# A change to a kernel

A Trainium2 kernel in raw Bass. Each change is traced through the code before it is run; then its result is given, and at the end why.

## The inputs

From the reference program:

~~~python
D_MODEL = 1024
BATCH = 1
SEQ = 256
DEPTH = 1
N_MEM = 256
DA_HEADS = 4
DA_HEAD_DIM = 64
DA_V_DIM = 2 * DA_HEAD_DIM
DA_WIDTH = DA_HEADS * 2 * DA_HEAD_DIM
ROPE_THETA = 10000.0
Q_BLOCK = 128
SSM_WIDTH = 512
SSM_GROUP = 16
SSM_GROUPS = SSM_WIDTH // SSM_GROUP
SSM_STATE = 64
X_HEADS = 4
X_HEAD_DIM = D_MODEL // X_HEADS
N_EXPERTS = 32
TOP_K = 4
D_FF = D_MODEL
SWIGLU_LIMIT = 7.0
SWIGLU_ALPHA = 1.702
MOE_BLOCK = 256
EPS = 1e-6
IN_WIDTH = 3 * DA_WIDTH + SSM_WIDTH + 2 * D_MODEL
IN_SPLITS = (DA_WIDTH, 2 * DA_WIDTH, 3 * DA_WIDTH, 3 * DA_WIDTH + SSM_WIDTH, 3 * DA_WIDTH + SSM_WIDTH + D_MODEL)
kernel_name = 'hybrid_diffattn_s5_moe_encoder_layer'
~~~

The reference program's inputs, by name, type and shape:

~~~text
x: float32 [1, 256, 1024]
mem: float32 [1, 256, 1024]
norm_mix_g: float32 [1, 1024]
w_in: float32 [1, 1024, 4096]
lambda_q1: float32 [1, 64]
lambda_k1: float32 [1, 64]
lambda_q2: float32 [1, 64]
lambda_k2: float32 [1, 64]
subln_g: float32 [1, 128]
ssm_a_re: float32 [1, 2, 32, 64]
ssm_a_im: float32 [1, 2, 32, 64]
ssm_log_dt: float32 [1, 2, 32]
ssm_b_re: float32 [1, 2, 32, 64, 16]
ssm_b_im: float32 [1, 2, 32, 64, 16]
ssm_c_re: float32 [1, 2, 32, 16, 64]
ssm_c_im: float32 [1, 2, 32, 16, 64]
ssm_d: float32 [1, 512]
w_glu: float32 [1, 512, 1024]
w_branch_attn: float32 [1, 512, 1024]
w_branch_ssm: float32 [1, 512, 1024]
w_mix_out: float32 [1, 1024, 1024]
norm_cross_g: float32 [1, 1024]
norm_mem_g: float32 [1, 1024]
w_xq: float32 [1, 1024, 1024]
w_xkv: float32 [1, 1024, 2048]
w_xo: float32 [1, 1024, 1024]
norm_ffn_g: float32 [1, 1024]
w_router: float32 [1, 1024, 32]
b_router: float32 [1, 32]
w_e1: float32 [1, 32, 1024, 2048]
b_e1: float32 [1, 32, 2048]
w_e2: float32 [1, 32, 1024, 1024]
b_e2: float32 [1, 32, 1024]
norm_final_g: float32 [1024]
~~~

## The kernel

This version passes the check below. Parts that the changes do not touch are left out, as marked.

~~~python
from contextlib import ExitStack
import concourse.bass as bass
from concourse import mybir
F32 = mybir.dt.float32
I32 = mybir.dt.int32
ALU = mybir.AluOpType
ACT = mybir.ActivationFunctionType
AX = mybir.AxisListType
P = 128
D = 1024
L = 256
KD = D // P
NT = L // P
HEADS = 4
DH = 64
WA = 512
G, NS, HG = 32, 64, 16
TC = 8
NC = L // TC
NE, TOPK = 32, 4
# ... lines 21 to 40 left out
C_END = C_TRI + NE
# ... lines 42 to 58 left out
def build(nc, T, out):
    ctx = ExitStack()
    with ctx:
# ... lines 62 to 65 left out
        ring = sb("ring", 8 * 2048 + 8 * 1024)
# ... lines 67 to 82 left out
        y4 = ring[:, 11264:12288].rearrange("p (t a h) -> p t a h", t=TC, a=8)
# ... lines 84 to 90 left out
        h3 = hres[:, :].rearrange("p (t n) -> p t n", t=NT)
        hnt = sb("hnt", KD * L)
        hnT = hnt[:, :].rearrange("p (k l) -> p k l", k=KD)
        a1 = sb("a1", 2048)
        a2 = sb("a2", 2048)
        t1, t2, t3 = sb("t1", 2048), sb("t2", 2048), sb("t3", 2048)
        gaT = a1[:, :].rearrange("p (k l) -> p k l", k=KD)
        gsT = a2[:, :].rearrange("p (k l) -> p k l", k=KD)
        pw = a1[0:G, :].rearrange("p (c t m) -> p c t m", c=2, t=TC)
        xn = a2[:, :].rearrange("p (t n) -> p t n", t=NT)
        usb = a2[:, 0:1024].rearrange("p (t n) -> p t n", t=NT)
        u4 = a2[:, 1024:2048].rearrange("p (t n) -> p t n", t=TC)
        u5 = a2[:, 0:1024].rearrange("p (a t h) -> p a t h", a=8, t=TC)
        qn = t1[:, 0:1024].rearrange("p (t n) -> p t n", t=NT)
        kn = t1[:, 1024:2048].rearrange("p (t n) -> p t n", t=NT)
        vn = t2[:, 0:1024].rearrange("p (t n) -> p t n", t=NT)
        qT = t2[:, 1024:2048].rearrange("p (h l) -> p h l", h=HEADS)
        kT0 = t3[:, 0:1024].rearrange("p (h l) -> p h l", h=HEADS)
# ... lines 109 to 117 stand in the diff
        taps = t1[:, 1024:2048].rearrange("p (a n) -> p a n", a=8)
        uT_ = sb("uT_", 1024)
        uT = uT_[:, :].rearrange("p (a n) -> p a n", a=8)
        ct_ = sb("ct_", 1024)
        ct = ct_[:, :].rearrange("p (c j n) -> p c j n", c=2, j=4)
        wi_ = sb("wi_", 1024)
        wpow = wi_[:, 0:512].rearrange("p (c t g) -> p c t g", c=2, t=TC)
        ipow = wi_[:, 512:1024].rearrange("p (c t g) -> p c t g", c=2, t=TC)
        oT = wi_[:, :].rearrange("p (h l) -> p h l", h=HEADS)
        yT = ct_[:, :].rearrange("p (j l) -> p j l", j=4)
        osT = uT_[:, :].rearrange("p (j l) -> p j l", j=4)
        graw = ring[0:4 * KD, 16384:16384 + P]
        gains = sb("gains", 4 * KD)
        st = sb("st", 64)
# ... lines 132 to 135 left out
        pt = [ctx.enter_context(nc.psum_tensor(f"pt{i}", [P, 1024], F32)) for i in range(4)]
        PA, PB, PC, PD = range(4)
        taps_dram = nc.dram_tensor("taps_dram", [G, HG, 272], F32, kind="Internal").ap()
        s_con = sem("const_loaded"); s_x = sem("x_loaded"); s_gain = sem("gains_loaded"); s_small = sem("s5_small_loaded")
        s_braw = sem("b_loaded"); s_craw = sem("c_loaded"); s_lamb = sem("lambda_loaded"); s_mem = sem("mem_loaded")
        s_u4 = sem("u4_regrouped"); s_tapw = sem("taps_written"); s_tap0 = sem("lag0_taps_written"); s_toep = sem("toeplitz_loaded")
        s_rt = sem("router_loaded"); s_b1 = sem("expert_bias_loaded"); s_gf = sem("final_gain_loaded")
        s_out = sem("out_written"); s_dskip = sem("d_loaded")
# ... lines 144 to 150 stand in the diff
            tokv""".split()
        S = {n: sem(n) for n in names}
        s_w1 = [sem(f"w1_chunk{k}_loaded") for k in range(KD)]
        s_w2 = [sem(f"w2_pair{k}_loaded") for k in range(KD // 2)]
# ... lines 155 to 171 left out
        def slab_done(eng, name):
            eng.wait_ge(s_used, SLAB_END[name])
        w1_dram = T["w_e1"].rearrange("a e (k p) n -> (a e) k p n", p=P)
        w2_dram = T["w_e2"].rearrange("a e (k p) n -> (a e) p k n", p=P)
        def load_w1(eng, e, k):
            src = w1_dram[0, k] if e is None else w1_dram[bass.ds(e, 1), k].rearrange("a p n -> p (a n)")
            eng.dma_start(w1[:, k, :], src).then_inc(s_w1[k], 16)
        def load_w2(eng, e, kk):
            if e is None:
                src = w2_dram[0, :, 2 * kk:2 * kk + 2, :]
            else:
                src = w2_dram[bass.ds(e, 1), :, 2 * kk:2 * kk + 2, :].rearrange("a p k n -> p (a k) n")
            eng.dma_start(w2[:, 2 * kk:2 * kk + 2, :], src).then_inc(s_w2[kk], 16)
# ... lines 185 to 188 left out
        xT = part(512, 512).rearrange("p (c n s) -> p c n s", c=4, n=2)
# ... lines 190 to 202 left out
        lg = part(6272, NT * NE).rearrange("p (t e) -> p t e", t=NT)
# ... lines 204 to 209 left out
        gT = stage[0:NE, 6656:6656 + L]
        wr = uT_[:, 0:KD * NE].rearrange("p (k e) -> p k e", k=KD)
# ... lines 212 to 218 stand in the diff
        be1 = t3
        gffn = wi_[:, :]
        be2 = t2[0:NE, 0:D]
        brt = t1[:, 1024:1024 + NE]
        @block.sync
        def _(sp):
            sp.dma_start(h3, T["x"].rearrange("a (t p) n -> p (a t) n", p=P)).then_inc(s_x, 16)
            sp.dma_start(con[:, :], T["consts"]).then_inc(s_con, 16)
            for i, n in enumerate(("norm_mix_g", "norm_mem_g", "norm_cross_g", "norm_ffn_g")):
                sp.dma_start(graw[i * KD:(i + 1) * KD], T[n].rearrange("a (k p) -> (a k) p", p=P)).then_inc(s_gain, 16)
            pre = [(load_w1, k) for k in range(KD)] + [(load_w2, k) for k in range(KD // 2)]
            for i, (slab, w, r, c) in enumerate(SLOT_USES):
                if i >= STAGE:
                    sp.wait_ge(s_used, i - STAGE + 1)
                src = T[w][0, r:r + WA, c:c + WA].rearrange("(k p) n -> p k n", p=P)
                sp.dma_start(slot[i % STAGE], src).then_inc(s_slot[i % STAGE], 16)
# ... lines 235 to 241 left out
            def refill(it, e):
                for k in range(KD):
                    sp.wait_ge(m_w1u, KD * (it - 1) + k + 1)
                    load_w1(sp, e, k)
                for kk in range(KD // 2):
                    sp.wait_ge(m_w2u, (KD // 2) * (it - 1) + kk + 1)
# ... lines 248 to 256 left out
            sp.dma_start(out.rearrange("a (t p) n -> p (a t) n", p=P), h3).then_inc(s_out, 16)
            sp.wait_ge(s_out, 16)
        @block.gpsimd
        def _(pool):
            steps = [0]
            def link(ins):
                steps[0] += 1
                ins.then_inc(s_p, 1)
                pool.wait_ge(s_p, steps[0])
# ... lines 266 to 268 left out
            pool.dma_start(are, T["ssm_a_re"].rearrange("a d g p -> g (a d) p")).then_inc(s_small, 16)
            pool.dma_start(aim, T["ssm_a_im"].rearrange("a d g p -> g (a d) p")).then_inc(s_small, 16)
# ... lines 271 to 273 left out
            for c, n in enumerate(("ssm_c_re", "ssm_c_im")):
                for d in range(2):
                    dst = craw[:, c, :, d * NS:(d + 1) * NS]
                    src = T[n][0, d].rearrange("(j a) h p -> (a h) j p", j=4)
                    pool.dma_start(dst, src).then_inc(s_craw, 16)
            for c, n in enumerate(("ssm_b_re", "ssm_b_im")):
                for d in range(2):
                    pool.dma_start(braw[d * NS:(d + 1) * NS, c], T[n][0, d].rearrange("g p h -> p g h")).then_inc(s_braw, 16)
            for i, n in enumerate(("lambda_q1", "lambda_k1", "lambda_q2", "lambda_k2")):
                pool.dma_start(lamb[:, i * DH:(i + 1) * DH], T[n].broadcast_to([P, DH])).then_inc(s_lamb, 16)
            pool.dma_start(st[:, 32:33], T["subln_g"].rearrange("a p -> p a"), allow_slow_non_contiguous=True).then_inc(s_dskip, 16)
            pool.dma_start(st[:, 36:40], T["ssm_d"].rearrange("a (j p) -> p (a j)", p=P),
                           allow_slow_non_contiguous=True).then_inc(s_dskip, 16)
            pool.wait_ge(S["taba"], 1)
            pool.wait_ge(S["cta"], 1)
            cr = ct[:, 0].rearrange("p j (a h) -> p (j a) h", h=HG)
            cn = ct[:, 1].rearrange("p j (a h) -> p (j a) h", h=HG)
            for t in range(TC):
                lr = wpow[:, 0, t, :].unsqueeze(2).to_broadcast([P, G, HG])
                li = wpow[:, 1, t, :].unsqueeze(2).to_broadcast([P, G, HG])
                link(pool.tensor_tensor(tmp_p, cr, lr, ALU.mult))
                link(pool.tensor_tensor(s5w[:, 0, :, t, :], cn, li, ALU.mult))
                link(pool.tensor_tensor(s5w[:, 0, :, t, :], tmp_p, s5w[:, 0, :, t, :], ALU.add))
                link(pool.tensor_tensor(tmp_p, cr, li, ALU.mult))
                link(pool.tensor_tensor(s5w[:, 1, :, t, :], cn, lr, ALU.mult))
                last = pool.tensor_tensor(s5w[:, 1, :, t, :], s5w[:, 1, :, t, :], tmp_p, ALU.subtract)
# ... lines 300 to 305 stand in the diff
            pool.wait_ge(s_tapw, 8 * 16)
# ... lines 307 to 314 stand in the diff
            pool.wait_ge(S["xop"], 2)
            pool.dma_start(brt, T["b_router"].broadcast_to([P, NE])).then_inc(s_rt, 16)
            link(pool.memset(t3[:, :], 0.0))
            pool.dma_start(t3[0:NE, :], T["b_e1"].rearrange("a e n -> (a e) n")).then_inc(s_b1, 16)
            pool.dma_start(be2, T["b_e2"].rearrange("a e n -> (a e) n")).then_inc(s_b1, 16)
            pool.dma_start(gfin, T["norm_final_g"].rearrange("(a n) -> a n", a=1).broadcast_to([P, D])).then_inc(s_gf, 16)
            pool.wait_ge(s_gf, 32)
            pool.wait_ge(S["tokp"], 8)
            for t in range(NT):
                pool.tensor_tensor(xn[:, t], xn[:, t], gffn, ALU.mult).then_inc(S["hn3"], 1)
        @block.tensor
        def _(pe):
            readers = [[], [], [], []]
            slots_used = [0]
            def take(u, *who):
                for name, n in readers[u]:
                    pe.wait_ge(S[name], n)
                readers[u] = list(who)
            def turn(dst, src):
                n = src.shape[0]
                return pe.transpose(dst, src, ident[0:n, 0:n])
            def weights(slab):
                got = []
                while slots_used[0] < len(SLOT_USES) and SLOT_USES[slots_used[0]][0] == SLAB_NO[slab]:
                    i = slots_used[0]
                    pe.wait_ge(s_slot[i % STAGE], 16 * (i // STAGE + 1))
                    got.append(slot[i % STAGE])
                    slots_used[0] += 1
                return got
            def natural(slab, u, xT, *who):
                ws = weights(slab)
                take(u, *who)
                for t in range(NT):
                    for k in range(4 * len(ws)):
                        last = pe.matmul(pt[u][:, 512 * t:512 * t + 512], xT[:, k, t * P:(t + 1) * P],
                                         ws[k // 4][:, k % 4, :], start=(k == 0), stop=(k == 4 * len(ws) - 1))
                        if t == NT - 1 and k % 4 == 3:
                            last.then_inc(s_used, 1)
            def flipped(slab, u, xT, *who):
                ws = weights(slab)
                take(u, *who)
                for m in range(4):
                    for k in range(4 * len(ws)):
                        last = pe.matmul(pt[u][:, L * m:L * m + L], ws[k // 4][:, k % 4, m * P:(m + 1) * P], xT[:, k, :],
# ... lines 359 to 378 stand in the diff
            pe.wait_ge(S["tabsrc"], 1)
            take(PC, ("taba", 1))
            for c in range(2):
                for t in range(TC):
                    turn(pt[PC][:, (c * TC + t) * G:(c * TC + t + 1) * G], pw[:, c, t, :])
            for c in range(2):
                last = turn(pt[PC][:, 512 + c * G:512 + (c + 1) * G], prep[:, 4096 + c * P:4096 + (c + 1) * P])
            last.then_inc(S["tabp"], 1)
# ... lines 387 to 391 left out
            last.then_inc(S["ctp"], 1)
            natural("k", PA, hnT, ("rope", 2))
            natural("v", PB, hnT, ("vev", 1))
            pe.wait_ge(S["u4r"], 1)
# ... lines 396 to 398 left out
            last.then_inc(S["utp"], 1)
# ... lines 400 to 407 left out
            def scores(h):
# ... lines 409 to 414 left out
                last.then_inc(S["scp"], 1)
            def turn_probs(h):
                pe.wait_ge(S["pwv"], h + 1)
# ... lines 418 to 421 left out
                last.then_inc(S["wtp"], 1)
            def values(h):
                pe.wait_ge(S["wta"], h + 1)
# ... lines 425 to 432 left out
            pe.wait_ge(S["vev"], 1)
# ... lines 434 to 446 left out
            pe.wait_ge(S["bspl"], 1)
# ... lines 448 to 472 left out
            for i, (u, read) in enumerate(((PB, "zka"), (PD, "zkv"))):
                take(u, (read, 1))
                for a in range(4 * i, 4 * i + 4):
                    for j in range(4):
# ... lines 477 to 488 stand in the diff
                for a in range(4 * i, 4 * i + 4):
                    for c in range(2):
# ... lines 491 to 535 stand in the diff
                take(u, ("xmx", i + 1), ("xex", 4 * (i + 1)))
                for hh in range(2):
                    for t in range(NT):
                        for m in range(2):
                            k = 4 * i + 2 * hh + m
                            last = pe.matmul(pt[u][:, 512 * hh + L * t:512 * hh + L * (t + 1)], gsT[:, k, P * t:P * (t + 1)],
# ... lines 542 to 552 left out
            pe.wait_ge(S["mva"], 2)
            for i, u in enumerate((PA, PB)):
                pe.wait_ge(S["xta"], i + 1)
                take(u, ("xoa", i + 1))
                for hh in range(2):
                    h = 2 * i + hh
# ... lines 559 to 579 stand in the diff
            pe.matmul(pt[PD][:, 0:NE], up, msk[:, 0, :], start=True, stop=True)
            pe.matmul(pt[PD][:, NE:2 * NE], ones, msk[:, 0, :], start=True, stop=False)
# ... lines 582 to 677 left out
        def _(act):
            def square(src, scratch, col):
                act.activation(scratch, src, ACT.Square, accum_out=st[:, col:col + 1]).then_inc(S["sumsq"], 1)
            def root(src, dst, n, width, count=None):
                if count is not None:
                    act.wait_ge(S["sumsq"], count)
                act.activation(st[:, dst:dst + n], st[:, src:src + n], ACT.Sqrt, scale=1.0 / width,
                               bias=st[:, 60:61]).then_inc(S["root"], 1)
            def copy(dst, src):
                return act.activation(dst, src, ACT.Copy)
            def unit(u, pat=None, **kw):
                return pt[u][:, :] if pat is None else pt[u][:, :].rearrange(pat, **kw)
# ... lines 690 to 716 left out
            copy(u5, u4.rearrange("p t (a h) -> p a t h", a=8)).then_inc(S["u4r"], 1)
            slab_done(act, "v")
            copy(vn, unit(PB, "p (t n) -> p t n", t=NT)).then_inc(S["vev"], 1)
            act.wait_ge(S["utp"], 1)
            copy(uT_[:, :], unit(PC)).then_inc(S["uta"], 1)
            slab_done(act, "ga0")
            act.wait_ge(S["tabp"], 1)
            copy(a1[:, 0:1024], unit(PA)).then_inc(S["gates"], 1)
            act.wait_ge(S["qkp"], 1)
            copy(t2[:, 1024:2048], unit(PD)).then_inc(S["qka"], 1)
# ... lines 727 to 729 left out
            copy(big[DH:P, 0:1024], pt[PC][DH:P, :]).then_inc(S["qka"], 1)
            def exps(h):
                act.wait_ge(S["smx"], h + 1)
                if h:
                    act.wait_ge(S["wtp"], h)
                for c in range(2):
                    for t in range(NT):
                        i = 2 * c + t
                        act.activation(prob[:, c, t], pt[PD][:, 512 * c + L * t:512 * c + L * (t + 1)], ACT.Exp,
                                       bias=sm[:, i:i + 1], scale=DH ** -0.5, accum_out=sm[:, 8 + i:9 + i]).then_inc(S["pex"], 1)
            def copy_probs(h):
                act.wait_ge(S["wtp"], h + 1)
                if h >= 2:
                    act.wait_ge(S["pvp"], h - 1)
                copy(wT[:, h % 2], pt[PC][:, 0:512].rearrange("p (k l) -> p k l", k=NT)).then_inc(S["wta"], 1)
            exps(0)
            slab_done(act, "ga1")
            copy(a1[:, 1024:2048], unit(PB)).then_inc(S["gates"], 1)
# ... lines 748 to 750 left out
            copy(a2[:, 0:1024], unit(PB)).then_inc(S["gates"], 1)
# ... lines 752 to 754 left out
            copy(a2[:, 1024:2048], unit(PB)).then_inc(S["gates"], 1)
# ... lines 756 to 758 left out
            copy(t1[:, 1024:2048], unit(PB)).then_inc(S["kta"], 1)
            act.wait_ge(S["kta"], 1)
            for j in range(4):
# ... lines 762 to 773 stand in the diff
            copy(ring[:, 22528:23552], unit(PB)).then_inc(S["zka"], 1)
            for i, u in enumerate((PB, PD)):
                act.wait_ge(S["ztp"], i + 1)
                for c in range(2):
# ... lines 778 to 814 stand in the diff
            for i, u in enumerate((PA, PB)):
                act.wait_ge(S["xmx"], i + 1)
                for hh in range(2):
                    for t in range(NT):
                        n = 2 * hh + t
                        act.activation(p2[:, 2 * i + hh, t], pt[u][:, 512 * hh + L * t:512 * hh + L * (t + 1)], ACT.Exp,
                                       bias=sm[:, 4 * i + n:4 * i + n + 1], scale=(D // HEADS) ** -0.5,
# ... lines 822 to 836 stand in the diff
            act.wait_ge(S["gdp"], 1)
            copy(gT, pt[PC][0:NE, 0:L]).then_inc(S["gda"], 1)
            act.wait_ge(S["ovi"], 1)
            act.activation(ysb, con[:, 0:1].to_broadcast([P, 512]), ACT.Copy, scale=0.0).then_inc(m_y, 1)
            act.activation(part(4608, 512), con[:, 0:1].to_broadcast([P, 512]), ACT.Copy, scale=0.0).then_inc(m_gs, 1)
            def block_of(it):
                act.wait_ge(m_g2, it + 1)
                act.activation(hsg, hg, ACT.Sigmoid, scale=GATE_ALPHA).then_inc(m_sig, 1)
                act.wait_ge(m_st, it + 1)
                act.wait_ge(m_sc, it + 1)
                copy(part(4608, 512), pt[PD][:, 512:1024]).then_inc(m_gs, 1)
                act.wait_ge(m_at, it + 1)
                copy(part(3584, 512), pt[PC][:, 0:512]).then_inc(m_hT, 1)
                act.wait_ge(m_w2u, (KD // 2) * (it + 1))
                copy(ysb, pt[PD][:, 512:1024]).then_inc(m_y, 1)
# ... lines 852 to 858 left out
            for t in range(NT):
                square(pt[(PA, PB)[t]][:, :], a1[:, 0:D], 16 + t)
                act.wait_ge(S["sumsq"], 4 * NT + t + 1)
            root(16, 18, NT, D)
        @block.vector
        def _(dve):
            steps = [0]
            def link(ins):
                steps[0] += 1
                ins.then_inc(s_v, 1)
                dve.wait_ge(s_v, steps[0])
            def bc(x, shape):
# ... lines 871 to 891 stand in the diff
                                                lamb[:, (2 * i + 1) * DH:(2 * i + 2) * DH], 1.0, 0.0, ALU.mult, ALU.add,
                                                st[:, 41 + i:42 + i])
            last.then_inc(S["lamx"], 1)
            are, aim, dt = prep[:, 0:128], prep[:, 128:256], prep[:, 258:260]
            ad, th, mag, kk, red, sn, ab, cs = (prep[:, 384 + 128 * i:512 + 128 * i] for i in range(8))
            d2 = lambda x: x.rearrange("p (d m) -> p d m", d=2)
            dve.wait_ge(s_small, 48)
            dve.wait_ge(S["dtl"], 1)
            dtb = dt.unsqueeze(2).to_broadcast([G, 2, NS])
            dve.tensor_tensor(d2(ad), d2(are), dtb, ALU.mult).then_inc(S["mag"], 1)
# ... lines 902 to 909 left out
            dve.tensor_scalar(ab, ab, TWO_PI / 4, None, ALU.add).then_inc(S["red"], 1)
            dve.wait_ge(S["trig"], 1)
# ... lines 912 to 996 left out
            def row_max(h):
                dve.wait_ge(S["scp"], h + 1)
                link(dve.tensor_reduce(sm[:, 4:8], pt[PD][:, :].rearrange("p (i l) -> p i l", i=4), AX.X, ALU.max))
                dve.tensor_scalar(sm[:, 0:4], sm[:, 4:8], -DH ** -0.5, None, ALU.mult).then_inc(S["smx"], 1)
            def weigh(h):
                dve.wait_ge(S["pex"], 4 * (h + 1))
# ... lines 1003 to 1009 left out
                last.then_inc(S["pwv"], 1)
# ... lines 1011 to 1025 left out
            dve.wait_ge(S["tabp"], 1)
# ... lines 1027 to 1035 left out
            link(dve.tensor_reduce(k0s, k0.rearrange("p j a h -> p j h a"), AX.X, ALU.add))
            for j in range(4):
                last = dve.scalar_tensor_tensor(tap0[:, j], con[:, C_M16:C_M16 + HG], st[:, 36 + j:37 + j],
                                                k0s[:, j], ALU.mult, ALU.add)
            last.then_inc(S["kse"], 1)
# ... lines 1041 to 1067 stand in the diff
            prod = lam8[:, 128:256].rearrange("p (f c g) -> p f c g", f=2, c=2)
            for k in range(1, NC):
                link(dve.tensor_tensor(prod, l8, xst[:, k - 1].unsqueeze(2).to_broadcast([P, 2, 2, G]), ALU.mult))
                link(dve.tensor_tensor(prod[:, 0], prod[:, 0], prod[:, 1], ALU.add))
                last = dve.tensor_tensor(xst[:, k], prod[:, 0], zst[:, k], ALU.add)
# ... lines 1073 to 1081 left out
            last.then_inc(S["entv"], 1)
            dve.wait_ge(S["sgm"], 1)
            def gate_attention(i, u):
# ... lines 1085 to 1095 stand in the diff
                                  ALU.mult).then_inc(S["bsv"], 1)
# ... lines 1097 to 1111 stand in the diff
                dve.tensor_scalar(sm[:, 4 * i:4 * i + 4], sm[:, 24:28], -(D // HEADS) ** -0.5, None, ALU.mult).then_inc(S["xmx"], 1)
                dve.wait_ge(S["xmx"], i + 1)
            for i in range(2):
                dve.wait_ge(S["xex"], 4 * (i + 1))
                link(dve.reciprocal(sm[:, 16 + 4 * i:20 + 4 * i], sm[:, 8 + 4 * i:12 + 4 * i]))
                for n in range(4):
# ... lines 1118 to 1137 stand in the diff
                link(dve.tensor_reduce(pse[:, 1, t:t + 1], gate[:, t], AX.X, ALU.add))
                link(dve.reciprocal(pse[:, 1, t:t + 1], pse[:, 1, t:t + 1]))
                dve.tensor_scalar(gate[:, t], gate[:, t], pse[:, 1, t:t + 1], None, ALU.mult).then_inc(S["gdv"], 1)
# ... lines 1141 to 1167 left out
            def place(it, e, chain):
# ... lines 1169 to 1173 left out
                dve.tensor_copy(ecol, con[:, bass.ds(e, 1)].to_broadcast([P, SLOTS])).then_inc(m_sel, 1)
# ... lines 1175 to 1180 left out
            def block_of(it):
# ... lines 1182 to 1191 left out
                dve.wait_ge(m_w1u, KD * it + 1)
                place(it + 1, dve.value_load(idx[0:1, bass.ds(it + 1, 1)], min_val=0, max_val=NE - 1), chain)
                dve.wait_ge(m_w1u, KD * (it + 1))
# ... lines 1195 to 1205 left out
                block_of(e)
            n_extra = dve.value_load(idx[0:1, NE + EXTRA + 1:NE + EXTRA + 2], min_val=0, max_val=EXTRA)
            with dve.Fori(0, EXTRA) as j:
                with dve.If(n_extra > j):
                    block_of(NE + j)
            dve.wait_ge(s_gf, 32)
            dve.wait_ge(S["root"], 6)
            link(dve.reciprocal(st[:, 18:18 + NT], st[:, 18:18 + NT]))
            for t in range(NT):
                dve.scalar_tensor_tensor(h3[:, t], pt[(PA, PB)[t]][:, :], st[:, 18 + t:19 + t], gfin, ALU.mult,
                                         ALU.mult).then_inc(S["gfin"], 1)
_INS = ["x", "mem", "norm_mix_g", "w_in", "lambda_q1", "lambda_k1", "lambda_q2", "lambda_k2", "subln_g",
        "ssm_a_re", "ssm_a_im", "ssm_log_dt", "ssm_b_re", "ssm_b_im", "ssm_c_re", "ssm_c_im", "ssm_d", "w_glu",
        "w_branch_attn", "w_branch_ssm", "w_mix_out", "norm_cross_g", "norm_mem_g", "w_xq", "w_xkv", "w_xo",
        "norm_ffn_g", "w_router", "b_router", "w_e1", "b_e1", "w_e2", "b_e2", "norm_final_g"]
def kernel(**inputs):
# ... lines 1222 to 1226 left out
    arrays, T = {}, {}
    for name in _INS:
        a = _np.ascontiguousarray(inputs[name])
        arrays[f"in_{name}"] = a
        T[name] = nc.dram_tensor(f"in_{name}", a.shape, _mybir.dt.from_np(a.dtype), kind="ExternalInput").ap()
    arrays["consts"] = constants()
    T["consts"] = nc.dram_tensor("consts", (P, C_END), F32, kind="ExternalInput").ap()
# ... lines 1234 to 1237 left out
~~~

## The check

Each version is built for the chip and then run in the instruction-level simulator with its race detector on. The run must end, and the outputs must be finite and agree with the reference within bounds. A version can fail by a data race, a semaphore race, a deadlock, NaN or inf, wrong values, a read of memory that it has not written, or a refusal by the build. The simulator fills memory that was never written with NaN and refuses most reads of bytes that still belong to an earlier tile. The race detector takes semaphore waits and drains, with what follows from them, as order. Queue order serves between TensorE's matmuls and transposes, except in the row-tile case below; on another engine it does not order a compute instruction's write after an earlier compute instruction's read, whatever the distance. It also counts as data races, when nothing orders them, two engines on one PSUM bank and 32-partition quadrant, reads included; two matmuls from different row tiles of one tiling mode into one bank and quadrant; and two Pool instructions in which different Q7 cores both read or both write the same 16 partitions, the cores being counted from each operand's start partition. A wait on an engine's compute instruction covers its earlier compute instructions. Most reads of SBUF or PSUM bytes last written under another tensor's name are refused, padding included.

## Change 1, to the kernel above

~~~diff
--- before.py
+++ after.py
@@ -109,9 +109,10 @@
         wT = t3[:, 1024:2048].rearrange("p (b k l) -> p b k l", b=2, k=NT)
         prob = t1[:, 0:1024].rearrange("p (c t l) -> p c t l", c=2, t=NT)
         on = t1[:, 1024:2048].rearrange("p (t h e) -> p t h e", t=NT, h=HEADS)
-        memT = t1[:, :].rearrange("p (k l) -> p k l", k=KD)
+        memT = t3[:, :].rearrange("p (k l) -> p k l", k=KD)
         mkT = t2[:, :].rearrange("p (k l) -> p k l", k=KD)
-        mn = t3[:, :].rearrange("p (t n) -> p t n", t=NT)
+        mn = hnt[:, :].rearrange("p (t n) -> p t n", t=NT)
+        mvn = t1[:, :].rearrange("p (t n) -> p t n", t=NT)
         big = sb("big", 1024 + 4 * HG)
         kT1 = big[:, 0:1024].rearrange("p (h l) -> p h l", h=HEADS)
         tap0 = big[:, 1024:].rearrange("p (j h) -> p j h", j=4)
@@ -144,7 +145,7 @@
         s_slot = [sem(f"slot{i}_loaded") for i in range(STAGE)]
         s_used = sem("slots_used")
         s_v = sem("dve_step"); s_a = sem("act_step"); s_p = sem("pool_step")
-        names = """root epsv ssq u4r usb dtl mag red trig tabsrc tabp taba bspl vev utp uta ctp cta scp smx pex pwv wtp wta pvp on
+        names = """root tile0 epsv ssq u4r usb dtl mag red trig tabsrc tabp taba bspl vev utp uta ctp cta scp smx pex pwv wtp wta pvp on
             otp ota lamx laml bp s5wd kp kta k0p kse kz ltp lta ltv zp zka zkv ztp zva zvv scan enta entv mka mva
             sgm bav yp ygel ytp graw yta gls osv bsv mh xqa xsp xmx xex xpn xtp xta xop xoa xh lgp lgv lex msk
             rkp rkv gdv gdp gda cup cuv ovp ovi acci hn3 gfin accd rope gates qkp qka sumsq normed tokp
@@ -212,7 +213,7 @@
         nbx = part(7168, 2)[0:NE]
         blk = part(7176, 2 * EXTRA + 1)[0:NE]
         p2 = a1[:, :].rearrange("p (h t l) -> p h t l", h=HEADS, t=NT)
-        p2T = t1[:, :].rearrange("p (h k l) -> p h k l", h=HEADS, k=NT)
+        p2T = t3[:, :].rearrange("p (h k l) -> p h k l", h=HEADS, k=NT)
         glu_flat = big[:, 0:1024]
         hnT_flat = hnt[:, :]
         gfin = t1[:, 0:D]
@@ -300,6 +301,8 @@
                 if t < TC - 1:
                     link(last)
             last.then_inc(S["s5wd"], 1)
+            slab_done(pool, "gs1")
+            pool.dma_start(mn, T["mem"].rearrange("a (t p) n -> p (a t) n", p=P)).then_inc(s_mem, 16)
             pool.wait_ge(S["kse"], 1)
             pool.dma_start(taps_dram[:, :, 128:144].rearrange("(j a) h n -> (a h) j n", j=4), tap0).then_inc(s_tap0, 16)
             pool.wait_ge(s_tap0, 16)
@@ -307,8 +310,6 @@
             for t in range(TC):
                 pool.dma_start(toep[HG * t:HG * (t + 1)],
                                taps_dram[:, :, HG * (TC - t):HG * (TC - t) + P].rearrange("g h n -> h g n")).then_inc(s_toep, 16)
-            pool.wait_ge(S["pvp"], HEADS)
-            pool.dma_start(mn, T["mem"].rearrange("a (t p) n -> p (a t) n", p=P)).then_inc(s_mem, 16)
             slab_done(pool, "bs1")
             pool.dma_start(gffn, T["norm_ffn_g"].broadcast_to([P, D])).then_inc(s_gf, 16)
             pool.dma_start(wr, T["w_router"].rearrange("a (k p) e -> p (a k) e", p=P)).then_inc(s_rt, 16)
@@ -359,20 +360,45 @@
                                          start=(k == 0), stop=(k == 4 * len(ws) - 1))
                         if m == 3 and k % 4 == 3:
                             last.then_inc(s_used, 1)
-            def turn_tokens(src, units, norm):
+            def turn_some(src, i, u, norm):
                 pe.wait_ge(S["normed"], NT * (norm + 1))
-                for i, u in enumerate(units):
-                    take(u, ("tokv", 2 * norm + i + 1))
-                    for k in range(4):
-                        for t in range(NT):
-                            last = turn(pt[u][:, L * k + P * t:L * k + P * (t + 1)],
-                                        src[:, t, P * (4 * i + k):P * (4 * i + k + 1)])
-                    last.then_inc(S["tokp"], 1)
+                take(u, ("tokv", 2 * norm + i + 1))
+                for k in range(4):
+                    for t in range(NT):
+                        last = turn(pt[u][:, L * k + P * t:L * k + P * (t + 1)],
+                                    src[:, t, P * (4 * i + k):P * (4 * i + k + 1)])
+                last.then_inc(S["tokp"], 1)
+            def turn_tile(src, t, u, norm):
+                pe.wait_ge(S["normed"], NT * norm + t + 1)
+                take(u, ("tokv", 2 * norm + t + 1))
+                for k in range(KD):
+                    last = turn(pt[u][:, P * k:P * (k + 1)], src[:, t, P * k:P * (k + 1)])
+                last.then_inc(S["tokp"], 1)
+            def natural_tile(ws, t, u, xT, done, halfway=None):
+                take(u, (done, t + 1))
+                for n in range(2):
+                    for k in range(KD):
+                        if k == 4 and n == 0 and halfway:
+                            pe.wait_ge(S[halfway[0]], halfway[1])
+                        last = pe.matmul(pt[u][:, 512 * n:512 * (n + 1)], xT[:, k, P * t:P * (t + 1)],
+                                         ws[2 * n + k // 4][:, k % 4, :], start=(k == 0), stop=(k == KD - 1))
+                        if t == NT - 1 and k % 4 == 3:
+                            last.then_inc(s_used, 1)
+                        elif k == KD - 1 and n == 1:
+                            last.then_inc(S["tile0"], 1)
+            def flipped_tile(ws, t, u, m0, xT):
+                for m in range(4):
+                    for k in range(KD):
+                        last = pe.matmul(pt[u][:, L * m + P * t:L * m + P * (t + 1)], ws[m0 + k // 4][:, k % 4, m * P:(m + 1) * P],
+                                         xT[:, k, P * t:P * (t + 1)], start=(k == 0), stop=(k == KD - 1))
+                        if t == NT - 1 and m == 3 and k % 4 == 3:
+                            last.then_inc(s_used, 1)
             pe.wait_ge(s_con, 16)
             pe.wait_ge(s_gain, 64)
             turn(pt[PA][:, 0:4 * KD], graw).then_inc(S["graw"], 1)
             readers[PA] = [("tokv", 1)]
-            turn_tokens(xn, (PC, PD), 0)
+            turn_some(xn, 0, PC, 0)
+            turn_some(xn, 1, PD, 0)
             pe.wait_ge(S["tokv"], 2)
             natural("u", PA, hnT, ("usb", 1))
             natural("q", PB, hnT, ("rope", 1))
@@ -477,12 +503,7 @@
                         last = pe.matmul(pt[u][32 * j:32 * (j + 1), L * (a % 4):L * (a % 4 + 1)], uT[:, a, NC * j:NC * (j + 1)],
                                          lin[:, 8 * j + a].rearrange("p c m -> p (c m)"), start=True, stop=True)
                 last.then_inc(S["zp"], 1)
-            pe.wait_ge(S["on"], 2)
-            take(PC, ("ota", 1))
-            for h in range(HEADS):
-                for t in range(NT):
-                    last = turn(pt[PC][:, L * h + P * t:L * h + P * (t + 1)], on[:, t, h])
-            last.then_inc(S["otp"], 1)
+            turn_some(mn, 0, PC, 1)
             for i, (u, read) in enumerate(((PB, "zka"), (PD, "zkv"))):
                 pe.wait_ge(S[read], 1)
                 take(u, ("zva", 2 * i + 2), ("zvv", 2 * i + 2))
@@ -491,45 +512,60 @@
                         n = 2 * (a % 4) + c
                         last = turn(pt[u][:, P * n:P * (n + 1)], zk[:, a, P * c:P * (c + 1)])
                 last.then_inc(S["ztp"], 1)
-            turn_tokens(mn, (PA, PB), 1)
+            pe.wait_ge(S["on"], 1)
+            turn_some(mn, 1, PA, 1)
             pe.wait_ge(S["tokv"], 4)
             flipped("mk0", PC, memT, ("mka", 1))
             flipped("mk1", PD, memT, ("mka", 2))
-            natural("mv0", PA, memT, ("mva", 1))
+            pe.wait_ge(S["on"], 2)
+            take(PA, ("ota", 1))
+            for h in range(HEADS):
+                for t in range(NT):
+                    last = turn(pt[PA][:, L * h + P * t:L * h + P * (t + 1)], on[:, t, h])
+            last.then_inc(S["otp"], 1)
+            pe.wait_ge(S["ota"], 1)
+            natural("mv0", PB, memT, ("mva", 1))
             pe.wait_ge(s_toep, TC * 16)
             pe.wait_ge(S["enta"], 2)
             pe.wait_ge(S["entv"], 1)
-            take(PB, ("ygel", 1))
+            take(PD, ("ygel", 1))
             for a in range(8):
                 for i in range(3):
                     for j in range(4):
                         g = 8 * j + a
                         lhsT = uT[:, a, NC * j:NC * (j + 1)] if i == 0 else enter[:, i - 1, g]
                         rhs = toep[:, g] if i == 0 else s5w[:, i - 1, g].rearrange("p t h -> p (t h)")
-                        last = pe.matmul(pt[PB][32 * j:32 * (j + 1), P * a:P * (a + 1)], lhsT, rhs, start=(i == 0), stop=(i == 2))
+                        last = pe.matmul(pt[PD][32 * j:32 * (j + 1), P * a:P * (a + 1)], lhsT, rhs, start=(i == 0), stop=(i == 2))
             last.then_inc(S["yp"], 1)
             natural("mv1", PC, memT, ("mva", 2))
             pe.wait_ge(S["ygel"], 1)
-            take(PD, ("yta", 1))
+            take(PA, ("yta", 1))
             for t in range(TC):
-                last = turn(pt[PD][:, P * t:P * (t + 1)], y4[:, t])
+                last = turn(pt[PA][:, P * t:P * (t + 1)], y4[:, t])
             last.then_inc(S["ytp"], 1)
-            pe.wait_ge(S["ota"], 1)
-            flipped("ba0", PA, oT, ("bav", 1))
+            flipped("ba0", PB, oT, ("bav", 1))
             pe.wait_ge(S["yta"], 1)
             flipped("gl0", PC, yT, ("osv", 1))
             flipped("gl1", PD, yT, ("gls", 1))
-            flipped("ba1", PB, oT, ("bav", 2))
+            flipped("ba1", PA, oT, ("bav", 2))
             pe.wait_ge(S["osv"], 1)
-            flipped("bs0", PA, osT, ("bsv", 2))
+            flipped("bs0", PB, osT, ("bsv", 2))
             flipped("bs1", PC, osT, ("bsv", 4))
-            pe.wait_ge(S["bsv"], 4)
-            natural("mx0", PB, gaT, ("mh", 1))
-            natural("mx1", PD, gaT, ("mh", 2))
-            turn_tokens(xn, (PA, PB), 2)
+            pe.wait_ge(S["bsv"], 2)
+            ws = weights("mx0") + weights("mx1")
+            natural_tile(ws, 0, PD, gaT, "mh", ("bsv", 4))
+            natural_tile(ws, 1, PA, gaT, "mh")
+            turn_tile(xn, 0, PB, 2)
+            pe.wait_ge(S["tokv"], 5)
+            ws = weights("xq0") + weights("xq1")
+            take(PC, ("xqa", 1))
+            take(PD, ("xqa", 2))
+            flipped_tile(ws, 0, PC, 0, hnT)
+            flipped_tile(ws, 0, PD, 2, hnT)
+            turn_tile(xn, 1, PA, 2)
             pe.wait_ge(S["tokv"], 6)
-            flipped("xq0", PC, hnT, ("xqa", 1))
-            flipped("xq1", PD, hnT, ("xqa", 2))
+            flipped_tile(ws, 1, PC, 0, hnT)
+            flipped_tile(ws, 1, PD, 2, hnT)
             pe.wait_ge(S["mka"], 2)
             for i, u in enumerate((PA, PB)):
                 pe.wait_ge(S["xqa"], i + 1)
@@ -559,21 +595,22 @@
                     for m in range(2):
                         for k in range(NT):
                             last = pe.matmul(pt[u][:, 512 * hh + L * m:512 * hh + L * (m + 1)],
-                                             mn[:, k, L * h + P * m:L * h + P * (m + 1)], p2T[:, h, k],
+                                             mvn[:, k, L * h + P * m:L * h + P * (m + 1)], p2T[:, h, k],
                                              start=(k == 0), stop=(k == NT - 1))
                 last.then_inc(S["xop"], 1)
             pe.wait_ge(S["xoa"], 2)
-            natural("xo0", PC, hnT, ("xh", 1))
-            natural("xo1", PD, hnT, ("xh", 2))
-            turn_tokens(xn, (PA, PB), 3)
-            pe.wait_ge(S["tokv"], 8)
+            ws = weights("xo0") + weights("xo1")
+            natural_tile(ws, 0, PC, hnT, "xh")
+            natural_tile(ws, 1, PD, hnT, "xh")
             pe.wait_ge(s_rt, 32)
-            take(PD, ("lgv", 1))
-            for t in range(NT):
+            for t, u in ((0, PA), (1, PC)):
+                turn_tile(xn, t, u, 3)
+                pe.wait_ge(S["tokv"], 7 + t)
+                take(PB, ("lgv", t + 1))
                 for k in range(KD):
-                    last = pe.matmul(pt[PD][:, NE * t:NE * (t + 1)], hnT[:, k, P * t:P * (t + 1)], wr[:, k, :],
+                    last = pe.matmul(pt[PB][:, 512 * t:512 * t + NE], hnT[:, k, P * t:P * (t + 1)], wr[:, k, :],
                                      start=(k == 0), stop=(k == KD - 1))
-            last.then_inc(S["lgp"], 1)
+                last.then_inc(S["lgp"], 1)
             pe.wait_ge(S["msk"], NT)
             take(PD, ("rkv", 1))
             up = con[:, C_UP:C_UP + P]
@@ -762,12 +799,14 @@
                 for d in range(2):
                     act.dma_start(taps_dram[8 * j:8 * j + 8, :, 144 * d:144 * d + P].rearrange("a h n -> h a n"),
                                   taps[32 * j + HG * d:32 * j + HG * (d + 1)]).then_inc(s_tapw, 16)
+            act.wait_ge(s_mem, 16)
+            for t in range(NT):
+                square(mn[:, t], ring[:, 20480 + t * D:20480 + (t + 1) * D], 4 + t)
+            root(4, 6, NT, D, 2 * NT)
             copy_probs(3)
             for r in range(0, 8, 2):
                 act.wait_ge(S["ltp"], r + 1)
                 copy(ring[:, 8192 + 1024 * r:8192 + 1024 * (r + 1)], unit(PB)).then_inc(S["lta"], 1)
-            act.wait_ge(S["ssq"], 1)
-            root(20, 46, 8, 2 * DH)
             act.wait_ge(S["zp"], 1)
             act.wait_ge(S["k0p"], 1)
             act.wait_ge(S["kse"], 1)
@@ -778,37 +817,35 @@
                     src = pt[u][0:NS, :].rearrange("p (a c j k) -> p c k j a", a=4, c=2, j=4)[:, c]
                     dst = zst[0:NS, :, c, :].rearrange("p k (j a) -> p k j a", j=4)[:, :, :, 4 * i:4 * i + 4]
                     copy(dst, src).then_inc(S["zva"], 1)
-            act.wait_ge(S["otp"], 1)
-            act.activation(wi_[:, :], unit(PC), ACT.Copy, scale=st[:, 33:34]).then_inc(S["ota"], 1)
-            act.wait_ge(s_mem, 16)
-            for t in range(NT):
-                square(mn[:, t], t2[:, t * D:(t + 1) * D], 4 + t)
-            root(4, 6, NT, D, 2 * NT)
+            act.wait_ge(S["ssq"], 1)
+            root(20, 46, 8, 2 * DH)
             act.activation(a1[:, :], a1[:, :], ACT.Sigmoid)
             act.activation(a2[:, :], a2[:, :], ACT.Sigmoid).then_inc(S["sgm"], 1)
             for i, u in enumerate((PC, PD)):
                 slab_done(act, f"mk{i}")
                 copy(t2[:, 1024 * i:1024 * (i + 1)], unit(u)).then_inc(S["mka"], 1)
+            act.wait_ge(S["otp"], 1)
+            act.activation(wi_[:, :], unit(PA), ACT.Copy, scale=st[:, 33:34]).then_inc(S["ota"], 1)
             slab_done(act, "mv0")
-            copy(mn[:, :, 0:512], unit(PA, "p (t n) -> p t n", t=NT)).then_inc(S["mva"], 1)
+            copy(mvn[:, :, 0:512], unit(PB, "p (t n) -> p t n", t=NT)).then_inc(S["mva"], 1)
             act.wait_ge(S["scan"], 1)
             for c in range(2):
                 copy(enter[0:NS, c, :, 1:NC], xst[0:NS, 0:NC - 1, c, :].rearrange("p k g -> p g k")).then_inc(S["enta"], 1)
             act.wait_ge(S["yp"], 1)
-            act.activation(y4, unit(PB, "p (a t h) -> p t a h", a=8, t=TC), ACT.Gelu_apprx_tanh).then_inc(S["ygel"], 1)
+            act.activation(y4, unit(PD, "p (a t h) -> p t a h", a=8, t=TC), ACT.Gelu_apprx_tanh).then_inc(S["ygel"], 1)
             slab_done(act, "mv1")
-            copy(mn[:, :, 512:1024], unit(PC, "p (t n) -> p t n", t=NT)).then_inc(S["mva"], 1)
+            copy(mvn[:, :, 512:1024], unit(PC, "p (t n) -> p t n", t=NT)).then_inc(S["mva"], 1)
             act.wait_ge(S["ytp"], 1)
             for j in range(4):
                 last = copy(yT[:, j].rearrange("p (k t) -> p t k", t=TC),
-                            unit(PD, "p (t j k) -> p j t k", t=TC, j=4)[:, j])
+                            unit(PA, "p (t j k) -> p j t k", t=TC, j=4)[:, j])
             last.then_inc(S["yta"], 1)
             slab_done(act, "gl1")
             act.activation(glu_flat, unit(PD), ACT.Sigmoid).then_inc(S["gls"], 1)
-            act.wait_ge(S["mh"], 2)
             for t in range(NT):
-                square(h3[:, t], hnT_flat[:, t * D:(t + 1) * D], 8 + t)
-            root(8, 10, NT, D, 3 * NT)
+                act.wait_ge(S["mh"], t + 1)
+                square(h3[:, t], t3[:, 0:D], 8 + t)
+                root(8 + t, 10 + t, 1, D, 2 * NT + t + 1)
             for i, u in enumerate((PC, PD)):
                 slab_done(act, f"xq{i}")
                 copy(a2[:, 1024 * i:1024 * (i + 1)], unit(u)).then_inc(S["xqa"], 1)
@@ -822,15 +859,14 @@
                                        accum_out=sm[:, 8 + 4 * i + n:9 + 4 * i + n]).then_inc(S["xex"], 1)
             for i, u in enumerate((PC, PD)):
                 act.wait_ge(S["xtp"], i + 1)
-                copy(t1[:, 1024 * i:1024 * (i + 1)], unit(u)).then_inc(S["xta"], 1)
+                copy(t3[:, 1024 * i:1024 * (i + 1)], unit(u)).then_inc(S["xta"], 1)
             for i, u in enumerate((PA, PB)):
                 act.wait_ge(S["xop"], i + 1)
                 copy(hnt[:, 1024 * i:1024 * (i + 1)], unit(u)).then_inc(S["xoa"], 1)
-            act.wait_ge(S["xh"], 2)
             for t in range(NT):
+                act.wait_ge(S["xh"], t + 1)
                 square(h3[:, t], a1[:, 0:D], 12 + t)
-                act.wait_ge(S["sumsq"], 3 * NT + t + 1)
-            root(12, 14, NT, D)
+                root(12 + t, 14 + t, 1, D, 3 * NT + t + 1)
             for t in range(NT):
                 act.wait_ge(S["msk"], t + 1)
                 act.activation(gate[:, t, :], lg[:, t, :], ACT.Exp, bias=pse[:, 0, t:t + 1]).then_inc(S["lex"], 1)
@@ -871,21 +907,38 @@
                 return x.to_broadcast(shape)
             def normed(norm, src, dst):
                 col = 4 * norm
-                dve.wait_ge(S["root"], (1, 3, 4, 5)[norm])
+                dve.wait_ge(S["root"], (1, 2)[norm])
                 link(dve.reciprocal(st[:, col + 2:col + 2 + NT], st[:, col + 2:col + 2 + NT]))
                 for t in range(NT):
                     dve.tensor_scalar(dst[:, t], src[:, t], st[:, col + 2 + t:col + 3 + t], None, ALU.mult).then_inc(S["normed"], 1)
-            def gained(norm, units, dst):
-                for i, u in enumerate(units):
-                    dve.wait_ge(S["tokp"], 2 * norm + i + 1)
-                    g = gains[:, norm * KD + 4 * i:norm * KD + 4 * i + 4].unsqueeze(2).to_broadcast([P, 4, L])
-                    dve.tensor_tensor(dst[:, 4 * i:4 * i + 4], pt[u][:, :].rearrange("p (k l) -> p k l", k=4), g,
-                                      ALU.mult).then_inc(S["tokv"], 1)
+            def gained(norm, i, u, dst):
+                dve.wait_ge(S["tokp"], 2 * norm + i + 1)
+                g = gains[:, norm * KD + 4 * i:norm * KD + 4 * i + 4].unsqueeze(2).to_broadcast([P, 4, L])
+                dve.tensor_tensor(dst[:, 4 * i:4 * i + 4], pt[u][:, :].rearrange("p (k l) -> p k l", k=4), g,
+                                  ALU.mult).then_inc(S["tokv"], 1)
+            def residual_tile(t, u, done):
+                if t == 0:
+                    dve.wait_ge(S["tile0"], {"mh": 1, "xh": 2}[done])
+                else:
+                    slab_done(dve, {"mh": "mx1", "xh": "xo1"}[done])
+                dve.tensor_tensor(h3[:, t], h3[:, t], pt[u][:, :], ALU.add).then_inc(S[done], 1)
+                dve.wait_ge(S[done], t + 1)
+            def norm_tile(norm, t):
+                col = 4 * norm + 2 + t
+                dve.wait_ge(S["root"], 3 + 2 * (norm - 2) + t + 1)
+                link(dve.reciprocal(st[:, col:col + 1], st[:, col:col + 1]))
+                dve.tensor_scalar(xn[:, t], h3[:, t], st[:, col:col + 1], None, ALU.mult).then_inc(S["normed"], 1)
+            def gained_tile(norm, t, u):
+                dve.wait_ge(S["tokp"], 2 * norm + t + 1)
+                g = gains[:, norm * KD:(norm + 1) * KD].unsqueeze(2).to_broadcast([P, KD, P])
+                dve.tensor_tensor(hnT[:, :, P * t:P * (t + 1)], pt[u][:, :].rearrange("p (k l) -> p k l", k=KD), g,
+                                  ALU.mult).then_inc(S["tokv"], 1)
             dve.memset(st[:, 60:61], EPS).then_inc(S["epsv"], 1)
             normed(0, h3, xn)
             dve.wait_ge(S["graw"], 1)
             link(dve.tensor_copy(gains[:, :], pt[PA][:, 0:4 * KD]))
-            gained(0, (PC, PD), hnT)
+            gained(0, 0, PC, hnT)
+            gained(0, 1, PD, hnT)
             dve.wait_ge(s_lamb, 64)
             for i in range(2):
                 last = dve.tensor_tensor_reduce(lamb[:, 2 * i * DH:(2 * i + 1) * DH], lamb[:, 2 * i * DH:(2 * i + 1) * DH],
@@ -1041,27 +1094,29 @@
             for r in range(1, 8, 2):
                 dve.wait_ge(S["ltp"], r + 1)
                 dve.tensor_copy(ring[:, 8192 + 1024 * r:8192 + 1024 * (r + 1)], pt[PD][:, :]).then_inc(S["ltv"], 1)
-            dve.wait_ge(S["zp"], 2)
-            dve.tensor_copy(ring[:, 23552:24576], pt[PD][:, :]).then_inc(S["zkv"], 1)
             dve.wait_ge(S["pvp"], HEADS)
             dve.wait_ge(S["wtp"], HEADS)
             dve.wait_ge(s_tapw, 8 * 16)
             dve.tensor_copy(t1[:, 1024:2048], pt[PA][:, :]).then_inc(S["on"], 1)
             dve.wait_ge(S["on"], 1)
-            link(dve.tensor_tensor(t1[:, 0:1024], t1[:, 1024:2048], t1[:, 1024:2048], ALU.mult))
-            dve.tensor_reduce(st[:, 20:28], t1[:, 0:1024].rearrange("p (i e) -> p i e", i=8), AX.X, ALU.add).then_inc(S["ssq"], 1)
-            dve.wait_ge(S["root"], 2)
-            link(dve.reciprocal(st[:, 46:54], st[:, 46:54]))
-            dve.tensor_tensor(on, on, st[:, 46:54].rearrange("p (t h) -> p t h", t=NT).unsqueeze(3)
-                              .to_broadcast([P, NT, HEADS, P]), ALU.mult).then_inc(S["on"], 1)
+            dve.wait_ge(S["zp"], 2)
+            dve.tensor_copy(ring[:, 23552:24576], pt[PD][:, :]).then_inc(S["zkv"], 1)
+            normed(1, mn, mn)
+            dve.wait_ge(S["wta"], HEADS)
+            gained(1, 0, PC, memT)
             for i, u in enumerate((PB, PD)):
                 dve.wait_ge(S["ztp"], i + 1)
                 for c in range(2):
                     src = pt[u][NS:P, :].rearrange("p (a c j k) -> p c k j a", a=4, c=2, j=4)[:, c]
                     dst = zst[NS:P, :, c, :].rearrange("p k (j a) -> p k j a", j=4)[:, :, :, 4 * i:4 * i + 4]
                     dve.tensor_copy(dst, src[:, ::-1]).then_inc(S["zvv"], 1)
-            normed(1, mn, mn)
-            gained(1, (PA, PB), memT)
+            gained(1, 1, PA, memT)
+            link(dve.tensor_tensor(t1[:, 0:1024], t1[:, 1024:2048], t1[:, 1024:2048], ALU.mult))
+            dve.tensor_reduce(st[:, 20:28], t1[:, 0:1024].rearrange("p (i e) -> p i e", i=8), AX.X, ALU.add).then_inc(S["ssq"], 1)
+            dve.wait_ge(S["root"], 3)
+            link(dve.reciprocal(st[:, 46:54], st[:, 46:54]))
+            dve.tensor_tensor(on, on, st[:, 46:54].rearrange("p (t h) -> p t h", t=NT).unsqueeze(3)
+                              .to_broadcast([P, NT, HEADS, P]), ALU.mult).then_inc(S["on"], 1)
             dve.wait_ge(S["zva"], 4)
             dve.wait_ge(S["zvv"], 4)
             link(dve.tensor_copy(xst[:, 0], zst[:, 0]))
@@ -1085,11 +1140,11 @@
                 slab_done(dve, f"ba{i}")
                 dve.tensor_tensor(a1[:, 1024 * i:1024 * (i + 1)], a1[:, 1024 * i:1024 * (i + 1)], pt[u][:, :],
                                   ALU.mult).then_inc(S["bav"], 1)
-            gate_attention(0, PA)
+            gate_attention(0, PB)
             dve.wait_ge(S["gls"], 1)
             dve.tensor_tensor(uT_[:, :], glu_flat, pt[PC][:, :], ALU.mult).then_inc(S["osv"], 1)
-            gate_attention(1, PB)
-            for i, u in enumerate((PA, PC)):
+            gate_attention(1, PA)
+            for i, u in enumerate((PB, PC)):
                 slab_done(dve, f"bs{i}")
                 dve.wait_ge(S["bav"], i + 1)
                 dve.tensor_tensor(a2[:, 1024 * i:1024 * (i + 1)], a2[:, 1024 * i:1024 * (i + 1)], pt[u][:, :],
@@ -1097,15 +1152,12 @@
                 dve.wait_ge(S["bsv"], 2 * i + 1)
                 dve.tensor_tensor(a1[:, 1024 * i:1024 * (i + 1)], a1[:, 1024 * i:1024 * (i + 1)],
                                   a2[:, 1024 * i:1024 * (i + 1)], ALU.add).then_inc(S["bsv"], 1)
-            def residual(prefix, units, done):
-                for i, u in enumerate(units):
-                    slab_done(dve, f"{prefix}{i}")
-                    hs = h3[:, :, 512 * i:512 * (i + 1)]
-                    dve.tensor_tensor(hs, hs, pt[u][:, :].rearrange("p (t n) -> p t n", t=NT), ALU.add).then_inc(S[done], 1)
-                dve.wait_ge(S[done], 2)
-            residual("mx", (PB, PD), "mh")
-            normed(2, h3, xn)
-            gained(2, (PA, PB), hnT)
+            residual_tile(0, PD, "mh")
+            norm_tile(2, 0)
+            gained_tile(2, 0, PB)
+            residual_tile(1, PA, "mh")
+            norm_tile(2, 1)
+            gained_tile(2, 1, PA)
             for i, u in enumerate((PA, PB)):
                 dve.wait_ge(S["xsp"], i + 1)
                 link(dve.tensor_reduce(sm[:, 24:28], pt[u][:, :].rearrange("p (i l) -> p i l", i=4), AX.X, ALU.max))
@@ -1118,20 +1170,24 @@
                     x = p2[:, 2 * i + n // 2, n % 2]
                     last = dve.tensor_scalar(x, x, sm[:, 16 + 4 * i + n:17 + 4 * i + n], None, ALU.mult)
                 last.then_inc(S["xpn"], 1)
-            residual("xo", (PC, PD), "xh")
-            normed(3, h3, xn)
-            gained(3, (PA, PB), hnT)
-            dve.wait_ge(S["lgp"], 1)
-            dve.tensor_tensor(lg, pt[PD][:, 0:NT * NE].rearrange("p (t e) -> p t e", t=NT),
-                              brt.unsqueeze(1).to_broadcast([P, NT, NE]), ALU.add).then_inc(S["lgv"], 1)
-            dve.wait_ge(S["lgv"], 1)
-            for t in range(NT):
+            residual_tile(0, PC, "xh")
+            norm_tile(3, 0)
+            gained_tile(3, 0, PA)
+            residual_tile(1, PD, "xh")
+            norm_tile(3, 1)
+            def top(t):
+                dve.wait_ge(S["lgp"], t + 1)
+                dve.tensor_tensor(lg[:, t], pt[PB][:, 512 * t:512 * t + NE], brt, ALU.add).then_inc(S["lgv"], 1)
+                dve.wait_ge(S["lgv"], t + 1)
                 link(dve.max(top8[:, t], lg[:, t]))
                 link(dve.tensor_scalar(pse[:, 0, t:t + 1], top8[:, t, 0:1], -1.0, None, ALU.mult))
                 link(dve.memset(top8[:, t, TOPK:8], 3.0e38))
                 link(dve.match_replace(rep[:, t], top8[:, t], lg[:, t], -3.0e38))
                 dve.tensor_tensor(msk[:, t], lg[:, t], rep[:, t], ALU.not_equal).then_inc(S["msk"], 1)
                 dve.wait_ge(S["msk"], t + 1)
+            top(0)
+            gained_tile(3, 1, PC)
+            top(1)
             for t in range(NT):
                 dve.wait_ge(S["lex"], t + 1)
                 link(dve.tensor_tensor(gate[:, t], gate[:, t], msk[:, t], ALU.mult))
~~~

### Trace

1. The diff, in order.
 - Aliases: `memT` goes to t3, `mn` to hnt, new `mvn` to t1.
 - Semaphore `tile0` is added; `p2T` goes to t3.
 - Pool: the mem DMA moves ahead of `kse`, behind `slab_done(pool, "gs1")`.
 - PE: helpers `turn_some`, `turn_tile`, `natural_tile`, `flipped_tile`; PSUM units are permuted for mem, on, mv, y, ba, bs, mx, xq and the logits.
 - ACT: mem squares and root come before `copy_probs(3)`, with scratch ring[20480:22528]; the ssq root comes later; norms 2 and 3 take one root per token tile.
 - DVE: per-tile residual, norm and gain; `on` scaling later; `top(t)` per tile.

2. Does the mem DMA overwrite hnt while hnT is read? hnT feeds u, q, k, v and the gates. The Pool waits for the gs1 slab count, which PE matmuls raise on completion; the Trainium skill's TensorE page has matmuls complete in program order. Later, `gained_tile(2, 0, PB)` rewrites hnt after `tokp` 5, behind both mn transposes. This closes.

3. memT in t3. `gained(1, 0, PC, memT)` writes t3[0:1024] (kT0) and `gained(1, 1, PA, memT)` writes t3[1024:2048] (wT). DVE has already waited `pvp` ≥ 4 and `wta` ≥ 4, and values(3) follows every scores read, so kT0 and wT are dead.

4. mvn in t1. ACT's first write follows `otp` (PE has read `on`) and `ssq` (DVE is done with t1[0:1024]). Taps leaving t1[1024:2048] are covered by DVE's `s_tapw` 128. brt and gfin land after `xop` 2, when mvn has been read. p2T in t3 follows mv1 through `slab_done(act, "mv1")`. The write under each name precedes its read.

5. Ring scratch 20480:22528. The names for those columns are in lines left out, so the printed lines do not decide. Nothing printed puts live data there: lin is 8192:16384, zk is 22528:24576.

6. Four-slot `weights("mx0") + weights("mx1")`: would it starve the staging? stage carries parts up to about column 7197, so with 2048-column slots it has at least four. All four are filled before one is released, which is feasible. Releases come on t = 1 at k = 3 and 7 for n = 0, then n = 1, in slot order.

7. Tile order. Residual 0 waits `tile0` ≥ 1 for mh and ≥ 2 for xh. `natural_tile` raises it once per call pair, at t = 0, n = 1, k = 7, after both banks of the unit are finished. Residual 1 waits for the mx1 or xo1 slab. In `flipped_tile`, t = 1 starts groups in a bank whose t = 0 groups are complete; the skill's PSUM page says first_mm clears bits, not data, so t = 0 columns stay.

8. Logits. t = 0 writes PB columns 0:32 (bank 0), t = 1 writes 512:544 (bank 1), and `take(PB, ("lgv", 2))` waits `lgv` 1. DVE runs norm_tile(3,1) before top(0), so `turn_tile(xn, 1, PC, 3)` finds `normed` at 8. No cycle there.

9. PE and ACT around mem. ACT waits s_mem before `copy_probs(3)`; s_mem needs s5wd and gs1, both earlier work. PE's mem transpose needs `normed` 4, then root 2; values(3) needs `wta` 4, which follows that root on ACT. `on` 1 then precedes `turn_some(mn, 1, PA, 1)`. `otp` needs `on` 2, which needs root 3, which ACT issues after the zva copies. No cycle is seen.

10. sumsq counts: norm 0 gives 2, mem 4, norm 2 gives 5 and 6, norm 3 gives 7 and 8. The final waits `4 * NT + t + 1` are 9 and 10. These agree.

11. Root counts. Before: norm 0 is 1, ssq 2, mem 3, norm 2 is 4, norm 3 is 5, final 6, matching `(1, 3, 4, 5)` and the closing `dve.wait_ge(S["root"], 6)`. After: norm 0 is 1, mem 2, ssq 3, norm 2 is 4 and 5, norm 3 is 6 and 7, final `root(16, 18, NT, D)` is 8. `normed` was altered to `(1, 2)`, the ssq wait to 3, `norm_tile` to 4 to 7. Was the closing wait altered as well? No hunk touches it. It still reads 6, and DVE itself already waited 7 in `norm_tile(3, 1)`.

12. What follows from 11? After the extra-block loop DVE waits s_gf 32 (met) and root 6 (met), then runs `reciprocal(st[:, 18:18 + NT], ...)`. ACT's write of st[18:20] waits on its squares of PA and PB. No other wait after the loop ties DVE to ACT's final root, so read and write of those columns are unordered, and DVE's write-back is unordered with ACT's write.

13. Second effect: `scalar_tensor_tensor(h3[:, t], pt[(PA, PB)[t]][:, :], ...)` reads PA and PB. Its order after PE's last accumulation formerly came through ACT's squares and the sixth root. Without that, DVE may read while PE writes or ACT squares the same banks; the skill's PSUM page counts two engines on one bank and quadrant as a collision.

14. Is st[18:20] written earlier? Printed st columns are norms 0:16, sums 16:18, 20:28, 32, 33, 36:40, 41:43, 46:54 and 60; none covers 18:20. If DVE runs ahead, its reciprocal takes never-written bytes, so NaN is a companion symptom.

15. Weighing: the mem, t1, t3, PSUM and tile reorderings close on printed waits, with the ring scratch undecided. The stale closing root count is reached on every run, since root 7 was passed long before. The missing order on st[18:20] and on PA and PB should be reported as a data race; a never-written read or NaN from st[18:20] is the next likeliest label.

Verdict before the run: it fails with a data race (chance of passing: 4 in 100).

### Result

The version read memory that it had not written, or went out of bounds.

~~~text
RuntimeError: Attempt to read data for sbuf tensor st (id: 21) accessed memory that's uninitialized
~~~

## Trying a fix

Steps 11, 12 and 14 found it. The message's `st` holds columns 18:20, first written by `root(16, 18, NT, D)`. That is now root 8, yet DVE's closing wait asks for 6, which is already met, so `reciprocal(st[:, 18:18 + NT], ...)` reads unwritten bytes.

~~~diff
--- before.py
+++ after.py
@@ -1266,5 +1266,5 @@
                     block_of(NE + j)
             dve.wait_ge(s_gf, 32)
-            dve.wait_ge(S["root"], 6)
+            dve.wait_ge(S["root"], 8)
             link(dve.reciprocal(st[:, 18:18 + NT], st[:, 18:18 + NT]))
             for t in range(NT):
~~~

Norm 0, mem and ssq give roots 1 to 3, the four token-tile roots 4 to 7, and the closing one 8, so the wait is reachable and exact. It also orders DVE behind ACT's squares of PA and PB. The other printed root and sumsq counts agree. The remaining risk is a race that the early stop hid, most likely over the mem scratch at ring 20480:22528, whose other names stand in left-out lines. Chance of passing: 85 in 100.

The patched version passed the check.

The run confirms that the wait for 8 is reached and that nothing else in the patched version fails the check; it was not run on a chip. The patch cures the fault and gives up nothing of the change, since DVE needs ACT's final root anyway. The forecast's fear about ring 20480:22528 rested on left-out lines, and no race was reported there. No other printed wait needs mending.

## Why change 1 failed

A wait for an absolute count stands for one producer only while the number of earlier increments stays fixed. The rule comes from the code; the Trainium skill's architecture page adds that engines synchronise only through semaphores. Before the change, the final root was the sixth increment, so the closing wait protected both the scale columns and the banks that ACT had squared. The same order is missing on a chip, which may then scale the output by stale bytes (not run).

The trace in hindsight. Steps 11 to 14 reach the cause; step 15 errs in ranking. It put the race first and called the never-written read "the next likeliest label". It did not ask which event the simulator likely meets first. The printed order points to it: DVE goes straight to the reciprocal, while ACT must first finish `square(pt[(PA, PB)[t]][:, :], a1[:, 0:D], 16 + t)` twice, wait for `sumsq` 9 and 10, and run the root. Step 14 had found no earlier writer of 18:20, so DVE's read is likely refused before ACT's conflicting write is there to be paired with it. Step 14's "If DVE runs ahead" left open what that order makes likely, and its NaN is not what came: the check refuses the read itself. Step 1 has a slip without effect on the cause: it lists xq among the permuted PSUM units, but xq stays on PC and PD.

The second fault, step 13's unordered read of PA and PB, hangs on the same wait. The patched version lacks it, since root 8 follows both squares. The failing run showed no such conflict.

To carry over. When increments of a semaphore are added, removed, split or reordered, recompute every absolute wait on it that the change can affect, unchanged lines included. If the early consumer reads bytes with no earlier writer and the producer has long work left, expect the uninitialised read to be reported before the race.
